# A change to a kernel

A Trainium2 kernel in Tile. Each change is traced through the code before it is run; then its result is given, and at the end why.

## The reference

~~~python
import math
import jax, jax.numpy as jnp
from jax import lax
import numpy as np
D_MODEL = 1024
BATCH = 1
SEQ = 2048
DEPTH = 1
D_MIX = D_MODEL
ATT_HEADS = 8
HEAD_DIM = 64
D_ATT = ATT_HEADS * HEAD_DIM
D_CONV = D_MIX - D_ATT
DILATED_PATTERNS = ((128, 1), (512, 4), (2048, 16))
ROPE_THETA = 500000.0
ROT_DIM = HEAD_DIM // 4
CONV_WIDTH = 31
N_MEM = 256
XATT_HEADS = 4
XATT_HEAD_DIM = D_MODEL // XATT_HEADS
D_FF = 4 * D_MODEL
D_IN = 3 * D_ATT + 2 * D_CONV
EPS = 1e-6
NEG_INF = -1e30
kernel_name = "hybrid_dilated_swa_conformer_encoder"
def rmsnorm(x, g):
    xf = x.astype(jnp.float32)
    var = jnp.mean(xf * xf, axis=-1, keepdims=True)
    return (xf * lax.rsqrt(var + EPS) * g.astype(jnp.float32)).astype(x.dtype)
def layernorm(x, g, b):
    xf = x.astype(jnp.float32)
    mu = jnp.mean(xf, axis=-1, keepdims=True)
    var = jnp.mean(jnp.square(xf - mu), axis=-1, keepdims=True)
    y = (xf - mu) * lax.rsqrt(var + EPS) * g.astype(jnp.float32) + b.astype(jnp.float32)
    return y.astype(x.dtype)
def partial_rotary(t):
    S = t.shape[1]
    half = ROT_DIM // 2
    freqs = ROPE_THETA ** (-jnp.arange(0, ROT_DIM, 2, dtype=jnp.float32) / ROT_DIM)
    ang = jnp.arange(S, dtype=jnp.float32)[:, None] * freqs[None, :]
    cos = jnp.cos(ang)[None, :, None, :]
    sin = jnp.sin(ang)[None, :, None, :]
    tf = t.astype(jnp.float32)
    x1, x2, rest = tf[..., :half], tf[..., half:ROT_DIM], tf[..., ROT_DIM:]
    rot = jnp.concatenate([x1 * cos - x2 * sin, x2 * cos + x1 * sin, rest], axis=-1)
    return rot.astype(t.dtype)
def to_strided(t, d):
    B, S = t.shape[:2]
    rest = t.shape[2:]
    t = jnp.moveaxis(t.reshape(B, S // d, d, *rest), 2, 1)
    return t.reshape(B * d, S // d, *rest)
def from_strided(t, d, B):
    N, L = t.shape[:2]
    rest = t.shape[2:]
    t = jnp.moveaxis(t.reshape(B, d, L, *rest), 1, 2)
    return t.reshape(B, L * d, *rest)
def banded_attention(q, k, v, half):
    N, L, H, Dh = q.shape
    blk = half
    nb = -(-L // blk)
    Lp = nb * blk
    pad = Lp - L
    qb = jnp.pad(q, ((0, 0), (0, pad), (0, 0), (0, 0))).reshape(N, nb, blk, H, Dh)
    kp = jnp.pad(k, ((0, 0), (blk, blk + pad), (0, 0), (0, 0)))
    vp = jnp.pad(v, ((0, 0), (blk, blk + pad), (0, 0), (0, 0)))
    def window(t):
        return jnp.concatenate(
            [t[:, i * blk:i * blk + Lp].reshape(N, nb, blk, H, Dh) for i in range(3)], axis=2)
    kb, vb = window(kp), window(vp)
    s = jnp.einsum('nbqhd,nbkhd->nbhqk', qb, kb).astype(jnp.float32) * (Dh ** -0.5)
    qpos = jnp.arange(nb)[:, None] * blk + jnp.arange(blk)[None, :]
    kpos = jnp.arange(nb)[:, None] * blk - blk + jnp.arange(3 * blk)[None, :]
    valid = ((jnp.abs(kpos[:, None, :] - qpos[:, :, None]) <= half)
             & (kpos >= 0)[:, None, :] & (kpos < L)[:, None, :])
    s = jnp.where(valid[None, :, None], s, NEG_INF)
    m = jnp.max(s, axis=-1, keepdims=True)
    p = jnp.exp(s - m)
    den = jnp.sum(p, axis=-1, keepdims=True)
    o = jnp.einsum('nbhqk,nbkhd->nbqhd', (p / den).astype(v.dtype), vb)
    lse = (m + jnp.log(den))[..., 0]
    o = o.reshape(N, Lp, H, Dh)[:, :L]
    lse = jnp.transpose(lse, (0, 1, 3, 2)).reshape(N, Lp, H)[:, :L]
    return o, lse
def dilated_sliding_attention(q, k, v):
    B = q.shape[0]
    outs, lses = [], []
    for window, d in DILATED_PATTERNS:
        half = window // (2 * d)
        o, lse = banded_attention(to_strided(q, d), to_strided(k, d), to_strided(v, d), half)
        outs.append(from_strided(o, d, B))
        lses.append(from_strided(lse, d, B))
    w = jax.nn.softmax(jnp.stack(lses, axis=0), axis=0)
    o = jnp.sum(w[..., None] * jnp.stack(outs, axis=0).astype(jnp.float32), axis=0)
    return o.astype(q.dtype)
def conformer_conv(a, g, conv_w, conv_b, ln_g, ln_b):
    u = a * jax.nn.sigmoid(g)
    C = u.shape[-1]
    u = lax.conv_general_dilated(
        u, conv_w.reshape(CONV_WIDTH, 1, C).astype(u.dtype),
        window_strides=(1,), padding=[((CONV_WIDTH - 1) // 2, (CONV_WIDTH - 1) // 2)],
        dimension_numbers=('NWC', 'WIO', 'NWC'), feature_group_count=C) + conv_b
    u = layernorm(u, ln_g, ln_b)
    return jax.nn.silu(u)
def setup_inputs(seed: int = 0) -> dict:
    key = jax.random.key(seed)
    ks = jax.random.split(key, 20)
    f32 = jnp.float32
    def w(k, shape, fan_in):
        return jax.random.normal(k, shape, f32) * (fan_in ** -0.5)
    def gain(k, shape):
        return 1.0 + 0.02 * jax.random.normal(k, shape, f32)
    return {
        "x": jax.random.normal(ks[0], (BATCH, SEQ, D_MODEL), f32),
        "mem": jax.random.normal(ks[1], (BATCH, N_MEM, D_MODEL), f32),
        "norm_mix_g": gain(ks[2], (DEPTH, D_MODEL)),
        "w_in": w(ks[3], (DEPTH, D_MODEL, D_IN), D_MODEL),
        "conv_w": w(ks[4], (DEPTH, CONV_WIDTH, D_CONV), CONV_WIDTH),
        "conv_b": 0.02 * jax.random.normal(ks[5], (DEPTH, D_CONV), f32),
        "conv_ln_g": gain(ks[6], (DEPTH, D_CONV)),
        "conv_ln_b": 0.02 * jax.random.normal(ks[7], (DEPTH, D_CONV), f32),
        "w_out": w(ks[8], (DEPTH, D_MIX, D_MODEL), D_MIX),
        "norm_x_g": gain(ks[9], (DEPTH, D_MODEL)),
        "norm_mem_g": gain(ks[10], (DEPTH, D_MODEL)),
        "w_xq": w(ks[11], (DEPTH, D_MODEL, D_MODEL), D_MODEL),
        "w_xk": w(ks[12], (DEPTH, D_MODEL, D_MODEL), D_MODEL),
        "w_xv": w(ks[13], (DEPTH, D_MODEL, D_MODEL), D_MODEL),
        "w_xo": w(ks[14], (DEPTH, D_MODEL, D_MODEL), D_MODEL),
        "norm_mlp_g": gain(ks[15], (DEPTH, D_MODEL)),
        "w_up": w(ks[16], (DEPTH, D_MODEL, D_FF), D_MODEL),
        "w_down": w(ks[17], (DEPTH, D_FF, D_MODEL), D_FF),
        "norm_final_g": gain(ks[18], (D_MODEL,)),
    }
def reference(x, mem, norm_mix_g, w_in, conv_w, conv_b, conv_ln_g, conv_ln_b, w_out,
              norm_x_g, norm_mem_g, w_xq, w_xk, w_xv, w_xo, norm_mlp_g, w_up, w_down,
              norm_final_g):
    B, S, _ = x.shape
    M = mem.shape[1]
    h = x
    for l in range(DEPTH):
        y = rmsnorm(h, norm_mix_g[l]) @ w_in[l]
        q = partial_rotary(y[..., 0:D_ATT].reshape(B, S, ATT_HEADS, HEAD_DIM))
        k = partial_rotary(y[..., D_ATT:2 * D_ATT].reshape(B, S, ATT_HEADS, HEAD_DIM))
        v = y[..., 2 * D_ATT:3 * D_ATT].reshape(B, S, ATT_HEADS, HEAD_DIM)
        att = dilated_sliding_attention(q, k, v).reshape(B, S, D_ATT)
        c0 = 3 * D_ATT
        conv = conformer_conv(y[..., c0:c0 + D_CONV], y[..., c0 + D_CONV:c0 + 2 * D_CONV],
                              conv_w[l], conv_b[l], conv_ln_g[l], conv_ln_b[l])
        h = h + jnp.concatenate([att, conv], axis=-1) @ w_out[l]
        xq = (rmsnorm(h, norm_x_g[l]) @ w_xq[l]).reshape(B, S, XATT_HEADS, XATT_HEAD_DIM)
        mn = rmsnorm(mem, norm_mem_g[l])
        xk = (mn @ w_xk[l]).reshape(B, M, XATT_HEADS, XATT_HEAD_DIM)
        xv = (mn @ w_xv[l]).reshape(B, M, XATT_HEADS, XATT_HEAD_DIM)
        sc = jnp.einsum('bshd,bmhd->bhsm', xq, xk).astype(jnp.float32) * (XATT_HEAD_DIM ** -0.5)
        pr = jax.nn.softmax(sc, axis=-1).astype(xv.dtype)
        xo = jnp.einsum('bhsm,bmhd->bshd', pr, xv).reshape(B, S, D_MODEL)
        h = h + xo @ w_xo[l]
        u = rmsnorm(h, norm_mlp_g[l]) @ w_up[l]
        h = h + jnp.square(jax.nn.relu(u)) @ w_down[l]
    return rmsnorm(h, norm_final_g)
_drawn_inputs = setup_inputs
def setup_inputs(seed=0):
    import zlib
    import numpy as np
    out = dict(_drawn_inputs(seed))
    spreads = {}
    factors = {'norm_mix_g': 5.658,
     'conv_b': 3.518,
     'conv_ln_g': 5.356,
     'conv_ln_b': 6.51,
     'norm_x_g': 8.0,
     'norm_mem_g': 8.0,
     'norm_mlp_g': 9.89,
     'norm_final_g': 8.463}
    for name, (base, spread) in spreads.items():
        noise = np.random.default_rng([zlib.crc32(name.encode()), seed]).standard_normal(out[name].shape)
        drawn = base * np.exp(spread * noise) if base else spread * noise
        out[name] = __import__('jax').numpy.asarray(drawn.astype(out[name].dtype))
    for name, factor in factors.items():
        out[name] = (out[name] * factor).astype(out[name].dtype)
    return out
~~~

## The kernel

This version passes the check below. Parts that the changes do not touch are left out, as marked.

~~~python
import math
from contextlib import ExitStack
from itertools import chain, islice
import numpy as np
import concourse.bass as bass
from concourse import mybir
from concourse.masks import make_identity
F32 = mybir.dt.float32
F32R = mybir.dt.float32r
F16 = mybir.dt.float16
BF16 = mybir.dt.bfloat16
I32 = mybir.dt.int32
# ... lines 13 to 16 left out
DRAM = bass.MemoryType.DRAM
P = 128
S = 2048
D = 1024
# ... lines 21 to 30 left out
KC = D // P
NG = S // 512
PADI = 16
ROW = 66
VW = 130
VR = 8 * VW
# ... lines 37 to 40 left out
def hybrid_layer(ctx, tc, A, out):
    nc = tc.nc
    ACT, DVE, POOL, PE = nc.scalar, nc.vector, nc.gpsimd, nc.tensor
    def pool(name, space=None, stack=ctx, side="left"):
        kw = {"reuse_waits": "tile", "side": side} if space is None else {"space": space}
        return stack.enter_context(tc.tile_pool(name=name, bufs=1, **kw))
    def dma(o, i, q=None):
        (q or nc.sync).dma_start(o, i)
    dr = pool("dram", DRAM)
# ... lines 50 to 55 left out
    def ps(kind, name, shape=(P, 512), dtype=F32):
# ... lines 57 to 60 left out
        return psp.tile(list(shape), dtype, tag=f"bank{banks[kind][n % len(banks[kind])]}", name=name)
    last = {}
    def after(stack, *names):
        for nm in names:
            if nm in last:
                stack.enter_context(tc.issue_after(last[nm].ins))
    def pinned(gen, *names):
        while True:
            with ExitStack() as st:
                after(st, *names)
                if next(gen, st) is st:
                    return
            yield
    def weave(main, *sides):
        due = [0.0] * len(sides)
        for _ in main:
            for i, (side, rate) in enumerate(sides):
                due[i] += rate
                while due[i] >= 1:
                    due[i] -= 1
                    next(side, None)
# ... lines 82 to 85 left out
    kscr = dr.tile([2, HD, H, 16, 160], F32R, name="kscr")
    qscr = dr.tile([2, HD, H, S], F32R, name="qscr")
    qfar = dr.tile([2, HD, H, 16, P], F32R, name="qfar")
    vtok = dr.tile([H // 2, 256 + S + 256, 2 * VW], F16, name="vtok")
    uscr = [dr.tile([P, 2080], F32, name=f"uscr{c}") for c in range(4)]
    xscr = [dr.tile([P, S], F32, name=f"xscr{k}") for k in range(KC)]
    cscr = [dr.tile([P, S], F32, name=f"cscr{c}") for c in range(4)]
    oscr = [dr.tile([S, 2 * ROW], F32, name=f"oscr{p}_1") for p in range(4)]
# ... lines 94 to 99 stand in the diff
    make_identity(nc, ident)
    ones = cst.tile([P, 4], F32, name="ones")
# ... lines 102 to 116 left out
    wsc = cst.tile([P, 96], F32, name="wsc")
# ... lines 118 to 120 left out
    acc2 = cst.tile([P, 112], F32, name="acc2")
# ... lines 122 to 134 left out
        for nm, key in (("norm_mix_g", "mix"), ("norm_x_g", "x"), ("norm_mlp_g", "mlp"),
                        ("conv_b", "conv_b"), ("conv_ln_g", "ln_g"), ("conv_ln_b", "ln_b")):
# ... lines 137 to 177 left out
    S_UP, S_DN, S_OUT, S_A, S_B = (bcol(i) for i in range(5))
# ... lines 179 to 207 left out
        yield from loads_ahead([one(i) for i in range(32)])
# ... lines 209 to 219 left out
    def sums_of(dst, spans, op):
        pc = ps("c", "sums")
        lo, hi = spans[0][0], spans[-1][1]
# ... lines 223 to 225 left out
    def bounds():
        t = bd[:, 32:56]
        c = [t[:, i:i + 1] for i in range(24)]
        with ExitStack() as st:
            after(st, "pe", "dve")
            sums_of((c[0], c[2], c[3], c[4], c[5]), (UPS, OUTS, AS, BS, XS), (ALU.max,) + (ALU.add,) * 4)
# ... lines 232 to 234 left out
        with ExitStack() as st:
# ... lines 236 to 238 left out
            TT(c[11], c[9], c[10], op=ALU.add)
            TS(c[12], c[11], 1024.0, None, op0=ALU.mult)
            TS(c[13], c[8], 2.0 ** 30, None, op0=ALU.mult)
# ... lines 242 to 248 stand in the diff
            TT(c[19], c[0], g2m, op=ALU.mult)
        yield
        pow2(bd[:, 0:4], bd[:, 8:12], None, 32768.0, "dve", of=t[:, 0:4])
        yield
        v = top.tile([P, 4], F32, tag="vs", name="bnd", bufs=2)
        with ExitStack() as st:
            after(st, "dve")
            pow2(bd[:, 4:5], bd[:, 12:13], None, 32768.0, of=c[4])
        yield
        pow2(bd[:, 16:19], bd[:, 20:23], None, 32768.0, "dve", of=t[:, 16:19])
        yield
        with ExitStack() as st:
            after(st, "dve")
            TS(v[:, 0:1], c[19], 1e-30, None, op0=ALU.max)
            POOL.tensor_tensor(v[:, 1:2], v[:, 0:1], mhalf, op=ALU.pow)
# ... lines 264 to 271 left out
            TS(gxm[:, 0:8], gv[:, 8:16], TX, None, op0=ALU.mult)
            TS(gxm[:, 8:16], gv[:, 16:24], TM, None, op0=ALU.mult)
# ... lines 274 to 285 stand in the diff
        DVE.tensor_tensor(t, t, sx[:, 1:2], op=ALU.mult)
        if key[0] == "a":
            c = cw[:, key[1]]
            DVE.tensor_scalar(c, c, t, None, op0=ALU.mult)
        else:
            DVE.tensor_scalar(wsc[:, n + 2:n + 3], t, 0.5 if key[0] == "g" else -0.125, None, op0=ALU.mult)
# ... lines 292 to 306 stand in the diff
        c = GV[key] + k
        return gv[:, c:c + 1]
    def rstd_col(dst, ss_ps, n, stat):
        v = stat.tile([P, 8], F32, tag="st_v", name="st_v", bufs=2)
        t = stat.tile([P, 8], F32, tag="st_t", name="st_t", bufs=2)
        DVE.tensor_scalar(v[:, :n], ss_ps, 1.0 / D, EPS, op0=ALU.mult, op1=ALU.add)
        newton_rsqrt(dst, v[:, :n], t[:, :n])
    def newton_rsqrt(dst, v, t):
        POOL.tensor_tensor(dst, v, mhalf.to_broadcast([P, v.shape[1]]), op=ALU.pow)
        DVE.tensor_tensor(t, dst, dst, op=ALU.mult)
        DVE.scalar_tensor_tensor(t, t, -0.5, v, op0=ALU.mult, op1=ALU.mult)
        DVE.scalar_tensor_tensor(dst, t, 1.5, dst, op0=ALU.add, op1=ALU.mult)
# ... lines 319 to 330 stand in the diff
    def mm3(o, lh, ll, rh, rl, first, end, more=False):
        PE.matmul(o, lh, rh, start=first, stop=False, skip_group_check=more)
        PE.matmul(o, lh, rl, start=False, stop=False, skip_group_check=more)
        last["pe"] = PE.matmul(o, ll, rh, start=False, stop=end, skip_group_check=more)
    w_in, w_out = A["w_in"][0], A["w_out"][0]
# ... lines 336 to 341 left out
    def conv_unit(c, n, alloc, u):
        acc = alloc("acc", (P, 512), f"cacc{c}_{n}")
        DVE.tensor_scalar(acc, u[:, 0:512], cw[:, c, 0:1], gain("conv_b", c), op0=ALU.mult, op1=ALU.add)
# ... lines 345 to 350 left out
    def conv_ln(n, alloc):
# ... lines 352 to 365 left out
        DVE.tensor_tensor(sm, cs[0], cs[1], op=ALU.add)
        DVE.tensor_tensor(sm, sm, cs[2], op=ALU.add)
        DVE.tensor_tensor(sm, sm, cs[3], op=ALU.add)
# ... lines 369 to 394 left out
        for c in range(4):
            th_ = alloc("hi", F16, f"lh{n}_{c}")
            tl_ = alloc("lo", F16, f"ll{n}_{c}")
            POOL.tensor_scalar(cs[c], cs[c], TC, None, op0=ALU.mult)
            ACT.copy(th_, cs[c])
            POOL.tensor_tensor(tl_, cs[c], th_, op=ALU.subtract)
# ... lines 401 to 404 left out
    wp = pool("weights")
    mems = ExitStack()
    xna = {3: pool("x3", stack=lin)}
    lp = pool("lin", stack=lin)
# ... lines 409 to 414 stand in the diff
        return xna[n].tile(list(shape), dtype, tag=f"x{part}{i}", name=name)
    def xtiles(n):
        m = 2 if n < 2 else 4
        for i in range(KC // m):
            for part, dst in (("h", XH_), ("l", XL_)):
                j = i if n < 2 else 2 * (n - 2) + i
                t = xpool(part, j, n if n < 2 else 3, f"x{part}{i}_{n}", (P, m, 512), F16)
                for e in range(m):
                    dst[m * i + e, n] = t[:, e]
    def load_nat(sp, src, name, bufs=10):
        t = [sp.tile([P, 512], F32, tag="nat", name=f"{name}_{e}", bufs=bufs) for e in range(2)]
        for e in range(2):
            dma(t[e], src[:, 512 * e:512 * e + 512])
# ... lines 428 to 442 stand in the diff
            DVE.tensor_reduce(acc2[:, 72 + int(name[1]):73 + int(name[1])], ss[:, 0:n], axis=AX.X, op=ALU.add)
        rstd_col(r[:, 0:n], ss[:, 0:n], n, sp)
        return r
    def xprep(sp, n):
        xtiles(n)
        nat = [load_nat(sp, A["x"][0, 512 * n + P * j:512 * n + P * (j + 1), :], f"xn{n}_{j}") for j in range(4)]
        r = rstd_nat(sp, nat, f"x{n}")
        rb = ps("c", f"rb{n}")
        bcast_rows(rb, r, 4)
        rbs = sp.tile([P, 512], F32, tag="rbs", name=f"rbs{n}", bufs=1)
        ACT.copy(rbs, rb)
        yield
        for k in range(KC):
# ... lines 456 to 467 left out
        return lp.tile(list(shape), dtype, tag="t2", name=name, bufs=8)
    def memory(sp):
        nat = [load_nat(sp, A["mem"][0, P * j:P * (j + 1), :], f"mn{j}") for j in range(2)]
        mh, ml = ([xpool(q, i, 3, f"m{q}{i}", (P, 4, NMEM)) for i in range(2)] for q in "hl")
        for k2 in range(KC // 2):
# ... lines 473 to 477 left out
            for e in range(2):
# ... lines 479 to 481 left out
                ACT.activation(hv, src, AF.Copy, scale=gain("mem", k))
                DVE.scalar_tensor_tensor(lv, src, gain("mem", k), f(hv), op0=ALU.mult, op1=ALU.subtract)
        r = rstd_nat(sp, nat, "m")
# ... lines 485 to 487 left out
        rbm = sp.tile([P, 2, NMEM], F32, tag="rbm", name="rbm")
        for q in range(2):
            ACT.activation(rbm[:, q], rb[:, 0:NMEM], AF.Copy, scale=-1.0 / 16.0)
        yield
        cnt = [0]
        def wtiles(name, shape=(P, 8, P)):
# ... lines 494 to 501 stand in the diff
            raw, hi, lo = wtiles(name, shape)
            dma(raw, src)
            ACT.copy(hi, raw)
            DVE.tensor_tensor(lo, raw, f(hi), op=ALU.subtract)
            return hi, lo
        def proj(w, name, th, tl):
            for j in range(KC):
                wh, wl = split(wcols(w, j * P), f"{name}{j}")
                pt = ps("mm", f"p{name}{j}")[:, 0:256]
                for k in range(KC):
                    mm3(pt, wh[:, k, :], wl[:, k, :], mh[k // 4][:, k % 4, :], ml[k // 4][:, k % 4, :],
                        k == 0, k == KC - 1)
                hv, lv = th[j // 4][:, j % 4, :], tl[j // 4][:, j % 4, :]
                ACT.copy(hv, pt)
# ... lines 516 to 519 left out
        def turned_w(j):
            raw, whi, wlo = wtiles(f"xq{j}")
# ... lines 522 to 537 left out
        for h in range(XH):
            wt, wts = wts, []
            for k2 in range(4):
# ... lines 541 to 547 left out
                ev = t2(f"ea{h}{k2}")
                DVE.tensor_tensor(ev, pt, rbm.rearrange("p q m -> p (q m)"), op=ALU.mult)
                q_ = sp.tile([P, 512], BF16, tag="junk", name="junk", bufs=1)
# ... lines 551 to 561 left out
        for j in range(2):
            wts.append(rows_w(j))
            yield
        for h in range(XH):
            wt, wts = wts, []
            for mc in range(2):
                for nh in range(2):
# ... lines 569 to 574 left out
                            e == 0, e == 1)
                    ev = t2(f"eb{h}{mc}{nh}")
# ... lines 577 to 583 stand in the diff
                    wts.append(rows_w(2 * h + 2 + mc))
                    yield
            yield
    def run(gens, steps):
        live = list(zip(gens, steps))
        while live:
            for g in list(live):
                for _ in range(g[1]):
                    if next(g[0], live) is live:
                        live.remove(g)
                        break
    def linear(wh, wl, n):
        pt = ps("mm", "lin")
        drain(linear_steps(pt, wh, wl, n))
        return pt
    def linear_steps(pt, wh, wl, n):
        for k in range(KC):
            mm3(pt, wh[:, k, :], wl[:, k, :], XH_[k, n], XL_[k, n], k == 0, k == KC - 1)
# ... lines 602 to 631 stand in the diff
                for _ in linear_steps(pt, wh, wl, n):
                    if fine:
                        yield
                if x == "g":
                    sig[n] = t2(f"sig{c}_{n}")
                    ACT.activation(sig[n], pt, AF.Tanh, scale=wcol((x, c), 2))
                else:
                    u = t2(f"u{c}_{n}")
                    last["dve"] = DVE.scalar_tensor_tensor(u, sig[n], 1.0, pt, op0=ALU.add, op1=ALU.mult)
                    dma(uscr[c][:, 15 + 512 * n:15 + 512 * (n + 1)], u)
                yield
        return unit("g", 3 * DATT + DCONV + c * P), unit("a", 3 * DATT + c * P)
    def vscale():
        for pr in range(4):
# ... lines 646 to 655 left out
            with ExitStack() as st:
# ... lines 657 to 662 left out
                POOL.tensor_tensor(v[:, 1:2], v[:, 0:1], mhalf, op=ALU.pow)
                DVE.tensor_scalar(v[:, 2:3], v[:, 1:2], VT, None, op0=ALU.mult)
                DVE.tensor_scalar(vmul[:, pr:pr + 1].bitcast(I32), v[:, 2:3].bitcast(I32), 0x7F800000, None,
                                  op0=ALU.bitwise_and)
# ... lines 667 to 682 stand in the diff
                pc = ps("c", f"vbc{g}{e}")
                bcast_rows(pc, vmul[:, 2 * g + e:2 * g + e + 1], 1)
            DVE.tensor_tensor(raw, raw, pc[:, 0:P].unsqueeze(1).to_broadcast([P, KC, P]), op=ALU.mult)
# ... lines 686 to 691 stand in the diff
            pt = ps("mm", f"v{g}_{t}")[:, 0:256]
# ... lines 693 to 698 stand in the diff
            ACT.activation(st[:, :, 0:HD], p3, AF.Copy, scale=1.0 / VT)
            last["dve"] = DVE.scalar_tensor_tensor(st[:, :, HD + 2:VW], p3, 1.0 / VT, st[:, :, 0:HD], op0=ALU.mult,
# ... lines 701 to 707 stand in the diff
        while p < P:
            h, d = divmod(c * P + p, 48)
            m = min(48 - d, P - p)
            o.append((p, h, 16 + d, m))
            p += m
        return o
    def lin_qk(isq, c):
        base = 0 if isq else DATT
# ... lines 716 to 722 stand in the diff
                    v[:, k, base:base + DATT].rearrange("p (h d) -> p h d", d=HD)[:, :, 0:16])
            yield
            yield from wscale(raw, key)
            yield
# ... lines 727 to 740 stand in the diff
                t.append(t2(f"rope{i}_{nm}{n}"))
                dma(t[i], A["rope"][i, :, 512 * n:512 * (n + 1)])
            return t
        nxt = rope(0)
# ... lines 745 to 753 left out
        for n in range(NG):
# ... lines 755 to 762 left out
            if n + 1 < NG:
                nxt = rope(n + 1)
# ... lines 765 to 796 left out
    def ln_tiles(pl):
        def alloc(role, dtype, name, shape=(P, 512)):
            if role[:3] == "col":
                return pl.tile(list(shape), F32, tag="cl_" + role, name=name)
            if role[:2] == "cs":
                return pl.tile(list(shape), F32, tag="u" if role[2] < "2" else "acc", name=name, bufs=2)
            return pl.tile(list(shape), dtype, tag="vr", name=name, bufs=2)
        return alloc
    def conv_units(pl, n, cs=(0, 1, 2, 3), ahead=True):
        def alloc(role, shape, name):
            return pl.tile(list(shape), F32, tag=role, name=name, bufs=2)
# ... lines 808 to 810 left out
        for i, c in enumerate(cs):
            nxt = conv_load(cs[i + 1], n, alloc) if ahead and i + 1 < len(cs) else None
            yield from conv_unit(c, n, alloc, u)
            u = nxt or (conv_load(cs[i + 1], n, alloc) if i + 1 < len(cs) else None)
    def conv(pl, n):
        yield from pinned(conv_units(pl, n), "dve")
        yield from conv_ln(n, ln_tiles(pl))
    def both(*gens):
        for _ in zip(*gens):
# ... lines 820 to 826 stand in the diff
            dma(vtok[:, t0:t0 + 256].rearrange("r (q x) e -> q r (x e)", q=64), zb)
        for c in range(4):
            dma(uscr[c][:, 0:15], zero[:, 0:15])
            dma(uscr[c][:, 15 + S:2080], zero[:, 0:17])
    with ExitStack() as st:
        sp = pool("stage", stack=st)
        setup0()
        mg = memory(sp)
        next(mg)
        next(mg)
        setup()
        run([mg, chain(xprep(sp, 0), xprep(sp, 1))], (3, 1))
        alln = tuple(range(NG))
        banks["mm"] = (0, 1, 2, 5, 6)
# ... lines 841 to 847 stand in the diff
        drain(later)
    mems.close()
    scp = pool("scan", stack=early, side="right")
    edges()
    vsc = vscale()
    scn = chain(scan(scp), bounds())
    with ExitStack() as st:
# ... lines 855 to 861 stand in the diff
        lbv = pool("lin_v", stack=st)
# ... lines 863 to 871 stand in the diff
    aq = pool("att_q", side="right")
    mask = pool("mask", side="right").tile([P, 6 * 256 + P], F32, name="mask")
    dma(mask, A["masks"])
    wk = pool("att_work", side="right")
    wk.tile([P, 144], F32, name="wpad")
    def att_probs(pat, m, so, dst, mn):
        nk = dst.shape[1]
        last["dve"] = DVE.tensor_tensor_reduce(dst, so, mask[:, 256 * m:256 * m + nk], 1.0, 3e38, ALU.add, ALU.min, mn)
        last["act"] = ACT.activation(dst, dst, AF.Exp, bias=mn, scale=-1.0)
    def att_turn(sm):
# ... lines 882 to 885 left out
        pl = wk.tile([P, 4, P], F16, tag="pl", name="pl", bufs=3)
        ACT.copy(ph, pt)
        DVE.tensor_tensor(pl, pt, ph, op=ALU.subtract)
# ... lines 889 to 1036 left out
    def att_units(p, far, then):
# ... lines 1038 to 1115 left out
        nxt = None if far else load_keys(0, p)
        for pr in range(H // 2):
            K = [load_keys(2 * pr + hh, p, hh) for hh in range(2)] if far else None
            o0 = aq.tile([P, 4, 2, ROW], F32, tag="o0", name=f"o0_{p}{pr}", bufs=2)
            tail = []
            for hh in range(2):
                h = 2 * pr + hh
                if far:
                    k, q_ = keys, K[hh][1]
# ... lines 1125 to 1128 left out
                else:
                    k, q_ = nxt
                    qs = (q_, turned(h, p, q_))
                for pat in order:
# ... lines 1133 to 1137 left out
                    if not far and pat == 0 and h < H - 1:
                        nxt = load_keys(h + 1, p)
# ... lines 1140 to 1142 left out
    def att(p, far=None):
# ... lines 1144 to 1151 left out
        for i, u in enumerate(chain(att_units(p, far, then), (None,) * 2)):
# ... lines 1153 to 1155 left out
            if a:
                next(a)
            with ExitStack() as st:
                if far and a:
                    after(st, "pe")
                for g in b if far and i == 50 else b[:1]:
                    if g:
                        next(g, None)
            next(comb, None)
            yield
            a, b = u, (b[1:] if i < 50 else []) + [a]
        for _ in comb:
# ... lines 1168 to 1186 stand in the diff
    qlow = low_parts(kq, 512, 2, "ql")
    with ExitStack() as st:
        p2_ = pool("att_far", stack=st, side="right")
# ... lines 1190 to 1196 stand in the diff
        def ln_alloc(role, dtype, name, shape=(P, 512)):
            if role[:3] == "col":
                return top.tile(list(shape), F32, tag="cl_" + role, name=name)
            if role in ("cs0", "cs1"):
                if not c01:
                    c01.append(aq.tile([P, 2, 512], F32, tag="ld", name="lc01"))
                return c01[0][:, int(role[2])]
            if role in ("cs2", "cs3", "sum"):
                return aq.tile(list(shape), F32, tag={"cs2": "cth", "cs3": "ctl", "sum": "cat"}[role], name=name)
# ... lines 1206 to 1214 stand in the diff
    wq = pool("w_post", side="right")
    xp_ = pool("post_x")
# ... lines 1217 to 1220 left out
    def tmp(name, bufs=4, dtype=F32, shape=(P, 512)):
        return pp.tile(list(shape), dtype, tag="tmp", name=name, bufs=bufs)
    def xquad(q, j, name):
        return xp_.tile([P, 4, 512], F16, tag=f"x{q}{j}", name=name)
    def ytile(q, k, name, dtype=F16):
        return yp.tile([P, 512], dtype, tag=f"y{q}{k}", name=name)
    def add_sq(hsl, ssum, first):
# ... lines 1228 to 1256 left out
    def resid_linear(load, rhs, korder, resid, hs, ssum, scale, gains, y, name, steps=False, wide=False):
# ... lines 1258 to 1344 left out
        for _ in range(3):
# ... lines 1346 to 1353 left out
        ACT.activation(rsb, rb, AF.Copy, scale=K_UP)
# ... lines 1355 to 1410 left out
    def last_mlp(hs, y, rsb):
# ... lines 1412 to 1428 left out
        def hidden(fg, c):
            wh, wl = wpost(wcols(w_up, fg * 512 + c * P), f"u{p}{fg}_{c}", S_UP)
# ... lines 1431 to 1446 left out
        def parts(rs_, c):
            r, j = rs_[c], c % 2
            lo, hi = r[:, 0:256], r[:, 256:512]
# ... lines 1450 to 1471 left out
        def quarter(fg, z, h):
            t = room(2 * z + h, f"b{fg}{z}{h}")
            dma(t, wcols(w_down, 512 * h, 512, (4 * fg + 2 * z, 4 * fg + 2 * z + 2)))
            return t
# ... lines 1476 to 1482 stand in the diff
        def seven(fg, b, first):
            left, right = slice(0, 256), slice(256, 512)
            half = {"A11": A1, "S3": S3, "S4": S4, "A12": [x[:, :, left] for x in A2], "A22": [x[:, :, right] for x in A2]}
# ... lines 1486 to 1489 left out
            for n, (key, w, pts, more, t0, c0) in enumerate((
# ... lines 1491 to 1494 left out
                wh, wl = piece(w, f"d{p}{fg}_{n}") if n else first
# ... lines 1496 to 1504 left out
        for fg in range(FG - 1):
            b = {4: room(4, "b")}
            for c in range(4):
# ... lines 1508 to 1511 left out
                if c == 3:
                    first = piece(b[0, 0], f"d{p}{fg}_0")
# ... lines 1514 to 1522 left out
        ws = [[wpost(wcols(w_down, 512 * c, 512, (4 * fg + 2 * z, 4 * fg + 2 * z + 2)), f"d{p}{fg}_{c}{z}", S_DN, (P, 2, 512))
               for z in range(2)] for c in range(2)]
        ss = top.tile([P, 8], F32, tag="fin", name="fin")
        for t in range(4):
            for c in range(2):
                pt = ps("tr", "dn")
                for k in range(4):
                    wh, wl = ws[c][k // 2]
                    mm3(pt, *(x[:, k, P * t:P * t + P] for x in hh), wh[:, k % 2], wl[:, k % 2], k == 0, k == 3)
                a = row(t)[:, 512 * c:512 * c + 512]
                DVE.scalar_tensor_tensor(a, pt, K_DN, a, op0=ALU.mult, op1=ALU.add)
                ACT.activation(tmp("sq"), a, AF.Square, accum_out=ss[:, 2 * t + c:2 * t + c + 1])
            sq = top.tile([P, 1], F32, tag="fsq", name="fsq", bufs=2)
            DVE.tensor_tensor(sq, ss[:, 2 * t:2 * t + 1], ss[:, 2 * t + 1:2 * t + 2], op=ALU.add)
# ... lines 1537 to 1542 left out
    for p in range(NG):
        main = post(p)
        if p == 0:
# ... lines 1546 to 1553 stand in the diff
            cg = conv(cv, p + 1)
            if p == 0:
# ... lines 1556 to 1562 stand in the diff
def _constants():
    q = np.arange(P)[:, None]
    big = np.float32(BIG)
# ... lines 1566 to 1587 left out
def kernel(**inputs):
# ... lines 1589 to 1602 left out
    for i, (shape, dtype) in enumerate(_OUTS):
        dt = _mybir.dt.from_np(_np.dtype(dtype))
        outs.append(nc.dram_tensor(f"out_{i}_dram", shape, dt, kind="ExternalOutput").ap())
# ... lines 1606 to 1610 left out
~~~

## The check

Each version is built for the chip and then run in the instruction-level simulator with its race detector on. The run must end, and the outputs must be finite and agree with the reference within bounds. A version can fail by a data race, a semaphore race, a deadlock, NaN or inf, wrong values, a read of memory that it has not written, or a refusal by the build. The simulator fills memory that was never written with NaN and refuses most reads of bytes that still belong to an earlier tile. Tile gives a tile its slot at its first write; tiles of one tag take their slots in the order in which the code first writes them, while other ready work may be reordered; a deadlock over slots is found when the kernel is built.

## Change 1, to the kernel above

~~~diff
--- before.py
+++ after.py
@@ -94,6 +94,8 @@
     ofar = [dr.tile([2, S, ROW], F32, name=f"oscr{p}_2") for p in range(4)]
     cath = [dr.tile([P, S], F16, name=f"cath{k}") for k in range(KC)]
     catl = [dr.tile([P, S], F16, name=f"catl{k}") for k in range(KC)]
+    gscr = [dr.tile([P, 2, 8, P], F16, name=f"gscr{i}") for i in range(8)]
+    vscr = dr.tile([P, 2, 8, 256], F16, name="vscr")
     ascr = dr.tile([XH // 2, P, KC, 2 * NMEM], F32, name="ascr")
     bscr = dr.tile([KC, P, KC, P], F32, name="bscr")
     ident = cst.tile([P, P], F32, name="ident")
@@ -242,7 +244,7 @@
             TT(c[16], c[12], c[13], op=ALU.max)
             DVE.scalar_tensor_tensor(c[14], c[13], 512.0, c[12], op0=ALU.mult, op1=ALU.add)
             DVE.scalar_tensor_tensor(c[14], c[14], c[2], c[5], op0=ALU.mult, op1=ALU.add)
-            DVE.scalar_tensor_tensor(c[14], c[4], 4.0, c[14], op0=ALU.mult, op1=ALU.add)
+            DVE.scalar_tensor_tensor(c[14], c[4], 16.0, c[14], op0=ALU.mult, op1=ALU.add)
             TS(c[15], c[14], 3.0, None, op0=ALU.mult)
             TT(c[17], c[15], g2x, op=ALU.mult)
             TT(c[18], c[15], g2m, op=ALU.mult)
@@ -274,12 +276,10 @@
         yield
     tiles_scaled = {}
     def wscale(raw, key):
-        if key in tiles_scaled:
-            yield
-            return
         n = tiles_scaled[key] = 4 * len(tiles_scaled)
         q = lp.tile([P, 1024], BF16, tag="wjunk", name="wjunk")
-        ACT.activation(q, raw.rearrange("p a b -> p (a b)"), AF.Square, accum_out=wsc[:, n + 3:n + 4])
+        w = raw.rearrange("p a b -> p (a b)")
+        DVE.tensor_tensor_reduce(q, w, w, 1.0, 0.0, ALU.mult, ALU.max, wsc[:, n + 3:n + 4])
         yield
         pow2(wsc[:, n:n + 1], wsc[:, n + 1:n + 2], wsc[:, n + 3:n + 4], 32768.0, "pe", "dve")
         t = wsc[:, n + 1:n + 2]
@@ -292,15 +292,13 @@
     def wcol(key, i):
         n = tiles_scaled[key] + i
         return wsc[:, n:n + 1]
-    def wsplit16(raw, key, name, lo_eng=None, views=None):
-        hi = wp.tile([P, 8, P], F16, tag="whi", name=f"whi_{name}", bufs=2)
-        lo = wp.tile([P, 8, P], F16, tag="wlo", name=f"wlo_{name}", bufs=2)
-        s = wcol(key, 0)
-        ACT.activation(raw, raw, AF.Copy, scale=s)
-        for of, to in views or ((lambda t: t,) * 2,):
-            ACT.copy(to(hi), of(raw))
-            (lo_eng or DVE).tensor_tensor(to(lo), of(raw), to(hi), op=ALU.subtract)
-        return hi, lo
+    def wsplit_views(raw, scale, name, views):
+        t = wp.tile([P, 2, 8, P], F16, tag="ws", name=f"ws_{name}", bufs=2)
+        ACT.activation(raw, raw, AF.Copy, scale=scale)
+        for of, to in views:
+            ACT.copy(to(t[:, 0]), of(raw))
+            DVE.tensor_tensor(to(t[:, 1]), of(raw), to(t[:, 0]), op=ALU.subtract)
+        return t
     def gain(key, k):
         if key == "mem":
             return gm[:, k:k + 1]
@@ -319,12 +317,13 @@
     def bcast_rows(dst_ps, col, n):
         for j in range(n):
             PE.transpose(dst_ps[:, j * P:(j + 1) * P], col[:, j:j + 1].to_broadcast([P, P]), ident)
-    def wsplit2(wp, raw, name, scale, bufs=2, shape=(P, 8, P)):
-        hi = wp.tile(list(shape), F16, tag="whi", name=f"whi_{name}", bufs=bufs)
-        lo = wp.tile(list(shape), F16, tag="wlo", name=f"wlo_{name}", bufs=bufs)
-        ACT.activation(hi, raw, AF.Copy, scale=scale)
-        DVE.scalar_tensor_tensor(lo, raw, scale, hi, op0=ALU.mult, op1=ALU.subtract)
-        return hi, lo
+    def wsplit2(wp, raw, name, scale, shape=(P, 8, P)):
+        t = wp.tile([P, 2, *shape[1:]], F16, tag="ws", name=f"ws_{name}", bufs=2)
+        ACT.activation(t[:, 0], raw, AF.Copy, scale=scale)
+        DVE.scalar_tensor_tensor(t[:, 1], raw, scale, t[:, 0], op0=ALU.mult, op1=ALU.subtract)
+        return t
+    def two(t):
+        return t[:, 0], t[:, 1]
     def wcols(w, c0, n=P, rows=None):
         v = w.rearrange("(k p) m -> p k m", p=P)
         return v[:, :, c0:c0 + n] if rows is None else v[:, rows[0]:rows[1], c0:c0 + n]
@@ -409,6 +408,7 @@
     lp.tile([P, 496], F32, name="lpad")
     xna.update({n: pool(f"x{n}", stack=early, side="right") for n in (0, 1)})
     xna[2] = pool("x2", stack=mems, side="right")
+    mwp = pool("memw", stack=mems, side="right")
     XH_ = {}
     XL_ = {}
     def xpool(part, i, n, name, shape=(P, 2, 512), dtype=F32R):
@@ -428,15 +428,19 @@
         return t
     def nat_cols(t, k):
         return t[k // 4][:, (k % 4) * P:(k % 4 + 1) * P]
-    def sumsq(sp, t, ss, j, n):
+    def sumsq(sp, t, ss, j, n, dve):
         for e in range(2):
             q = sp.tile([P, 512], BF16, tag="junk", name="junk", bufs=1)
-            ACT.activation(q, t[e], AF.Square, accum_out=ss[:, n * e + j:n * e + j + 1])
+            o = ss[:, n * e + j:n * e + j + 1]
+            if dve:
+                DVE.tensor_tensor_reduce(q, t[e], t[e], 1.0, 0.0, ALU.mult, ALU.add, o)
+            else:
+                ACT.activation(q, t[e], AF.Square, accum_out=o)
     def rstd_nat(sp, nat, name):
         n = len(nat)
         ss = sp.tile([P, 8], F32, tag="ss", name=f"ss{name}", bufs=2)
         for j in range(n):
-            sumsq(sp, nat[j], ss, j, n)
+            sumsq(sp, nat[j], ss, j, n, name in ("x2", "x3"))
         r = sp.tile([P, 4], F32, tag="rs", name=f"rs{name}", bufs=2)
         DVE.tensor_tensor(ss[:, 0:n], ss[:, 0:n], ss[:, n:2 * n], op=ALU.add)
         if name[0] == "x":
@@ -494,8 +498,8 @@
             i = cnt[0] % 4
             cnt[0] += 1
             if i < 2:
-                return [wp.tile(list(shape), dt, tag=t, name=f"m{t}_{name}", bufs=2)
-                        for t, dt in (("raw", F32), ("whi", F32R), ("wlo", F32R))]
+                return [pl.tile(list(shape), dt, tag=t, name=f"m{t}_{name}", bufs=b)
+                        for pl, t, dt, b in ((wp, "raw", F32, 3), (mwp, "whi", F32R, 2), (mwp, "wlo", F32R, 2))]
             return [xpool(q, j, 2, f"m{q}{j}_{name}", shape, dt)
                     for q, j, dt in (("h", i - 2, F32), ("h", i, F32R), ("l", i, F32R))]
         def split(src, name, shape=(P, 8, P)):
@@ -577,7 +581,7 @@
                     ACT.activation(ev, pt, AF.Copy, scale=rmem[:, mc:mc + 1])
                     q_ = sp.tile([P, 512], BF16, tag="junk", name="junk", bufs=1)
                     i_ = 56 + 4 * h + 2 * mc + nh
-                    ACT.activation(q_, ev, AF.Square, accum_out=acc2[:, i_:i_ + 1])
+                    DVE.tensor_tensor_reduce(q_, ev, ev, 1.0, 0.0, ALU.mult, ALU.max, acc2[:, i_:i_ + 1])
                     dma(bscr[4 * nh:4 * nh + 4, :, 2 * h + mc, :].rearrange("m p c -> p m c"),
                         ev.rearrange("p (m c) -> p m c", c=P))
                 if h < XH - 1:
@@ -602,30 +606,38 @@
             if k < KC - 1:
                 yield
     def pipeline(*units):
-        for _ in range(4):
-            next(units[0])
-        for _ in range(3 if len(units) > 1 else 0):
-            next(units[1])
+        def go(i, n=1):
+            for _ in range(n if i < len(units) else 0):
+                next(units[i])
+        for i, n in enumerate((4, 3, 1)):
+            go(i, n)
         for i, u in enumerate(units):
-            if i + 1 < len(units):
-                next(units[i + 1])
-            if i + 2 < len(units):
-                next(units[i + 2])
-            nxt = units[i + 2] if i + 2 < len(units) else iter(())
+            go(i + 1)
+            go(i + 3)
             for j, _ in enumerate(u):
                 if j == 0:
-                    next(nxt, None)
+                    go(i + 2)
                 yield
-            next(nxt, None)
+            go(i + 2)
     def glu(c, ns, fine=False):
         sig = {}
         def unit(x, c0):
-            raw = wp.tile([P, 8, P], F32, tag="raw", name=f"raw_{x}{c}{ns[0]}", bufs=2)
-            dma(raw, wcols(w_in, c0))
-            yield
-            yield from wscale(raw, (x, c))
-            yield
-            wh, wl = wsplit16(raw, (x, c), f"{x}{c}{ns[0]}", lo_eng=POOL)
+            again = (x, c) in tiles_scaled
+            if not again:
+                raw = wp.tile([P, 8, P], F32, tag="raw", name=f"raw_{x}{c}{ns[0]}", bufs=3)
+                dma(raw, wcols(w_in, c0))
+            yield
+            if again:
+                w = wp.tile([P, 2, 8, P], F16, tag="raw", name=f"wr_{x}{c}{ns[0]}", bufs=3)
+                dma(w, gscr[2 * c + (x == "a")])
+                yield
+            else:
+                yield from wscale(raw, (x, c))
+            yield
+            if not again:
+                w = wsplit2(wp, raw, f"{x}{c}{ns[0]}", wcol((x, c), 0))
+                dma(gscr[2 * c + (x == "a")], w)
+            wh, wl = two(w)
             yield
             for n in ns:
                 pt = ps("mm", "lin")
@@ -667,16 +679,20 @@
                 DVE.reciprocal(v[:, 3:4], vmul[:, pr:pr + 1])
                 DVE.scalar_tensor_tensor(vinv[:, pr:pr + 1], v[:, 3:4], VT, sx[:, 1:2], op0=ALU.mult, op1=ALU.mult)
             yield
-    def lin_v(g, ns):
+    def lin_v(g, ns, again=False, fine=False):
         raws = []
-        for e in range(2):
-            raws.append(wp.tile([P, 8, P], F32, tag="raw", name=f"raw_v{g}{e}", bufs=2))
+        for e in range(0 if again else 2):
+            raws.append(wp.tile([P, 8, P], F32, tag="raw", name=f"raw_v{g}{e}", bufs=3))
             dma(raws[e], wcols(w_in, 2 * DATT + 256 * g + P * e))
         yield
-        yield
-        yield
-        wh = lbv.tile([P, 8, 256], F16, tag="wvh", name=f"wvh{g}{ns[0]}")
-        wl = lbv.tile([P, 8, 256], F16, tag="wvl", name=f"wvl{g}{ns[0]}")
+        if again:
+            wv = lbv.tile([P, 2, 8, 256], F16, tag="wv", name=f"wvr{g}")
+            dma(wv, vscr)
+        yield
+        yield
+        if not again:
+            wv = lbv.tile([P, 2, 8, 256], F16, tag="wv", name=f"wv{g}")
+        wh, wl = two(wv)
         for e, raw in enumerate(raws):
             with ExitStack() as st:
                 after(st, "pe")
@@ -686,6 +702,8 @@
             es = slice(e * P, (e + 1) * P)
             ACT.copy(wh[:, :, es], raw)
             POOL.tensor_tensor(wl[:, :, es], raw, wh[:, :, es], op=ALU.subtract)
+        if not again and ns[-1] < NG - 1:
+            dma(vscr, wv)
         yield
         for t in range(4 * ns[0], 4 * ns[-1] + 4):
             n, j = divmod(t, 4)
@@ -693,6 +711,8 @@
             for k in range(KC):
                 sl = slice(j * P, (j + 1) * P)
                 mm3(pt, XH_[k, n][:, sl], XL_[k, n][:, sl], wh[:, k, :], wl[:, k, :], k == 0, k == KC - 1)
+                if fine and k % 2 and k < KC - 1:
+                    yield
             st = lbv.tile([P, 4, VW], F16, tag="vst", name=f"vst{g}_{t}", bufs=6)
             POOL.memset(st[:, :, HD:HD + 2], 1.0)
             p3 = pt.rearrange("p (h d) -> p h d", d=HD)
@@ -701,7 +721,7 @@
                                                    op1=ALU.subtract)
             dma(vtok[2 * g:2 * g + 2, 256 + P * t:256 + P * (t + 1)].rearrange("r t e -> t r e"),
                 st.rearrange("p (r h) e -> p r (h e)", r=2))
-            if t % 2:
+            if fine or t % 2:
                 yield
     def segs(c):
         o, p = [], 0
@@ -716,7 +736,7 @@
         nm = f"{'q' if isq else 'k'}{c}"
         key = ("q" if isq else "k", c)
         v = w_in.rearrange("(k p) m -> p k m", p=P)
-        raw = wp.tile([P, 8, P], F32, tag="raw", name=f"raw_{nm}", bufs=2)
+        raw = wp.tile([P, 8, P], F32, tag="raw", name=f"raw_{nm}", bufs=3)
         if c == "r":
             for k in range(KC):
                 dma(raw[:, k, :].rearrange("p (h j) -> p h j", j=16),
@@ -727,14 +747,14 @@
             views = [(lambda t, x=x: t.rearrange("p k (h x j) -> p k h x j", x=2, j=8)[:, :, :, x, :],
                       lambda t, x=x: t[:, :, x * 64:(x + 1) * 64].rearrange("p k (j h) -> p k h j", h=H))
                      for x in range(2)]
-            hi, lo = wsplit16(raw, key, nm, views=views)
+            hi, lo = two(wsplit_views(raw, wcol(key, 0), nm, views))
         else:
             for p, h, d, m in segs(c):
                 dma(raw[:, :, p:p + m], v[:, :, base + h * HD + d:base + h * HD + d + m])
             yield
             yield from wscale(raw, key)
             yield
-            hi, lo = wsplit16(raw, key, nm, lo_eng=POOL)
+            hi, lo = two(wsplit2(wp, raw, nm, wcol(key, 0)))
         def rope(n):
             t = []
             for i in range(2 if c == "r" else 0):
@@ -820,7 +840,7 @@
             yield
         drain(*gens)
     def edges():
-        zrow = wp.tile([64, 1, VR], F16, tag="raw", name="zrow", bufs=2)
+        zrow = wp.tile([64, 1, VR], F16, tag="raw", name="zrow", bufs=3)
         DVE.memset(zrow, 0.0)
         zb = zrow.to_broadcast([64, 4, VR])
         for t0 in (0, 256 + S):
@@ -841,7 +861,7 @@
         early01 = (0, 1)
         units = list(chain(glu(0, early01), glu(1, early01)))
         units += [lin_qk(isq, c) for c in ("r", 0, 1, 2) for isq in (False, True)]
-        steps = pipeline(*units, *glu(2, early01), lin_v(0, alln), *glu(3, early01), lin_v(1, alln))
+        steps = pipeline(*units, *glu(2, early01), lin_v(0, alln), *glu(3, early01), lin_v(1, early01))
         next(steps)
         later = chain(xprep(sp, 2), xprep(sp, 3))
         weave(islice(steps, 7), (later, 2.5))
@@ -855,7 +875,7 @@
         lbk = pool("lin_k", stack=st)
         cu = pool("conv0", stack=st)
         conv0 = pinned(conv_units(cu, 0, (0, 1), False), "dve")
-        weave(islice(steps, 31), (vsc, 0.42), (conv0, 0.58), (scn, 0.4))
+        weave(islice(steps, 31), (vsc, 0.42), (conv0, 0.58), (scn, 0.75))
         drain(vsc, conv0)
         next(steps)
     with ExitStack() as st:
@@ -863,9 +883,8 @@
         cu = pool("conv0b", stack=st)
         conv0 = pinned(conv_units(cu, 0, (2, 3), False), "dve")
         weave(islice(steps, 4), (scn, 1))
-        weave(islice(steps, 8), (conv0, 1), (scn, 1))
-        weave(islice(steps, 4), (scn, 1))
-        weave(steps, (conv0, 2.2), (scn, 2))
+        weave(islice(steps, 12), (conv0, 1.2), (scn, 1))
+        weave(steps, (conv0, 1), (scn, 2))
         drain(conv0, scn)
     early.close()
     kq = pool("att_keys", side="right")
@@ -1168,19 +1187,19 @@
             yield
     turn_w = [0]
     def wpost(src, name, scale, shape=(P, 8, P)):
-        raw = wp.tile(list(shape), F32, tag="raw", name=f"raw_{name}", bufs=2)
+        raw = wp.tile(list(shape), F32, tag="raw", name=f"raw_{name}", bufs=3)
         dma(raw, src)
         n = turn_w[0]
         turn_w[0] += 1
-        return wsplit2(wq if n % 4 > 1 else wp, raw, name, scale, shape=shape)
+        return two(wsplit2(wq if n % 4 > 1 else wp, raw, name, scale, shape=shape))
     wout = {}
     def ahead(m):
-        raw = wp.tile([P, 8, P], F32, tag="raw", name=f"raw_o0{m}", bufs=2)
+        yield
+        raw = wp.tile([P, 8, P], F32, tag="raw", name=f"raw_o0{m}", bufs=3)
         dma(raw, wcols(w_out, m * P))
         yield
         yield
-        yield
-        wout[m] = wsplit2(wp, raw, f"o0{m}", S_OUT)
+        wout[m] = two(wsplit2(wp, raw, f"o0{m}", S_OUT))
         turn_w[0] += 1
         yield
     banks.update(mm=(0, 1), S=(3, 4), T=(5, 6), O=(7, 2), c="T")
@@ -1190,7 +1209,8 @@
         p2_.tile([P, 16, 144], F32R, tag="k3", name="k3", bufs=2)
         qlow3 = low_parts(p2_, 1024, 2, "ql3")
         p2_.tile([P, 176], F32, name="farpad")
-        rest = pinned(pipeline(*(u for c in range(4) for u in glu(c, (2, 3), True)), ahead(0), ahead(1)), "pe")
+        lbv = pool("far_v", stack=st)
+        rest = pinned(pipeline(lin_v(1, (2, 3), True, True), *(u for c in range(4) for u in glu(c, (2, 3), True)), ahead(0), ahead(1)), "pe")
         for _ in range(38):
             next(rest)
         c01 = []
@@ -1206,9 +1226,9 @@
             return t2(name, dtype)
         ln0 = pinned(conv_ln(0, ln_alloc), "pe", "dve")
         first = pinned(att(0, p2_), "pe")
-        weave(islice(first, 50), (ln0, 0.33), (rest, 0.75))
+        weave(islice(first, 50), (ln0, 0.33), (rest, 1.0))
         drain(ln0)
-        weave(islice(first, 74), (rest, 0.75))
+        weave(islice(first, 74), (rest, 1.0))
         drain(rest)
     lin.close()
     banks.update(mm=(0, 1, 2), O=(7,))
@@ -1476,7 +1496,7 @@
         def piece(w, name):
             n = turn_w[0]
             turn_w[0] += 1
-            return wsplit2(wq if n % 4 > 1 else wp, w, name, S_DN, shape=(P, 2, 512))
+            return two(wsplit2(wq if n % 4 > 1 else wp, w, name, S_DN, shape=(P, 2, 512)))
         def sums(b):
             for o, x, y_ in ((b[0, 0], b[0, 1], b[0, 0]), (b[4], b[1, 1], b[0, 0]), (b[0, 1], b[1, 1], b[0, 1])):
                 DVE.tensor_tensor(o, x, y_, op=ALU.subtract)
@@ -1546,8 +1566,8 @@
             dsc = scan_down(pp)
             banks.update(S=(3,), m3=(4,))
             main_ = pinned(main, "pe")
-            weave(islice(main_, 4), (first, 2))
-            weave(islice(main_, 8), (first, 0.5))
+            weave(islice(main_, 4), (first, 2), (dsc, 1))
+            weave(islice(main_, 8), (first, 0.5), (dsc, 1))
             drain(first)
         sides = []
         if p + 1 < NG:
@@ -1556,7 +1576,7 @@
                 cg = chain(pinned(islice(cg, 8), "pe"), cg)
             sides = [(att(p + 1), 0.95), (cg, 0.6)]
         if p == 0:
-            weave(islice(main, 9), (dsc, 4), *sides)
+            weave(islice(main, 18), (dsc, 1.25), *sides)
             drain(dsc)
         weave(main, *sides)
         drain(*(g for g, _ in sides))
~~~

### Trace

1. Inventory, in diff order.
- DRAM: `gscr` (8 tiles [P,2,8,P] F16) and `vscr` ([P,2,8,256] F16).
- `bounds`: factor 4.0 becomes 16.0 on `c[4]`.
- `wscale`: early return gone; ACT sum of squares becomes a DVE reduce with max.
- `wsplit16` becomes `wsplit_views`; `wsplit2` returns one `ws` tile, `two` splits it.
- Pool `memw` on the right in `mems`; `sumsq` has a DVE branch for x2 and x3.
- `wtiles`: raw has 3 slots, whi and wlo move to `mwp`. The `bscr` row statistic becomes a max.
- `pipeline` loads three units ahead; `glu` and `lin_v` have reload paths; `lin_qk`, `edges`, `wpost`, `ahead` and `piece` follow.
- Unit list: `lin_v(1, early01)`; its other half goes to the far block with pool `far_v`.
- Weave rates: scn 0.75; one weave of 12 steps with conv0 at 1.2; rest at 1.0; dsc spread over main.

2. Is `tensor_tensor_reduce(q, w, w, 1.0, 0.0, ALU.mult, ALU.max, wsc[...])` legal and sufficient? `att_probs` uses the same operand order with 3e38 as the start of a min, so 0.0 starts a max of squares. Both inputs are the same SBUF tile, so they start in one quadrant and the hang the Trainium skill describes under "VectorE: DVE Perf Modes" does not arise. The accumulator is F32. A scale from the largest square keeps |w| times scale near or below 32768, under the fp16 limit, if `pow2` truncates; its body is left out.

3. `c[4]` is now a sum of row maxima over 16 columns. Four heads add, and |sum|² ≤ 4 times the sum of squares, so factor 16 still covers an element bound. `S_B` needs only the largest element, which the sum covers. The final bound loosens nothing visibly unsafe.

4. `wsplit2` computes `raw*scale - hi` with a power-of-two scale, equal to the old two-stage form. Size: [P,2,8,P] F16 is 4096 B; (P,2,512) gives [P,2,2,512], also 4096 B. Shapes match for `wh[:, k, :]`. `wsplit_views` applies the old slices to `t[:, 0]` and `t[:, 1]`.

5. Pipeline by hand. Start: unit 0 gets 4 steps, unit 1 gets 3, unit 2 gets 1. Trip i: `go(i + 1)` is its step 4 (split), `go(i + 3)` its step 1 (load), then two steps of i+2. Unit i+2 has 3 steps when trip i+1 begins, and gets its fourth there. `ahead` has exactly four yields, and `go` past the end does nothing.

6. Do raw slots run out? Numbering: glu 0 and 1 are units 0–3, lin_qk 4–11, glu2 12–13, lin_v(0) 14, glu3 15–16, lin_v(1) 17. At i=11: 12 is split, then 13, v0e0, v0e1 are live: 3. At i=12: 13 is split, 15 loads: 3. At i=13: v0 is split, 16 loads: 2. At i=14: 15 is split, v1e0 and v1e1 join 16: 3. `zrow` arrives with two raws pending: 3. On far reloads `w` lives through its matmuls: i-2, i-1, i make 3. No cycle is found.

7. Who writes `gscr` and `vscr` before the reload? Every `glu(c, early01)` writes `gscr[2*c + (x == "a")]`; `lin_v(1, early01)` has `ns[-1]` = 1 < 3 and writes `vscr`, while `lin_v(0, alln)` does not. All steps are run before `early.close()`. Both are tracked tiles, read later in program order.

8. Are v tokens 1024–2047 of heads 4–7 written before `att(0, p2_)` reads them? In fine mode each t yields 3+1 times; 8 t give 32 steps, and `for _ in range(38)` precedes the attention. The last `vtok` DMA is therefore traced first. `lbv` is rebound before the generator runs. This closes.

9. Space: wp loses 4 KiB net, `memw` adds 16 KiB, `far_v` adds about 14 KiB. Totals need lines left out. `dsc` is spread over 12+18 main steps and drained after main step 30 instead of 21; whether `post` reads the w_down scale before that is in left-out lines, open.

10. Conv weaving beside the early pipeline. `conv_units(cu, 0, (2, 3), False)` has ahead False, so `conv_load(3)` is traced only after conv unit 2 ends. That load reads `uscr[3]` for n=0 with its halo, thus columns written by `dma(uscr[c][:, 15 + 512*n:...], u)` of glu(3) for n=0 and n=1. Which order holds in the new schedule?

11. Main steps after the lin_k block: the pipeline gives 8 steps for units 0–3, then 31+1=32 for eight lin_qk units at 4 each. Then glu2 has 4, lin_v(0) has 16/2=8, glu3 has 4, and lin_v(1) now 4. The old code wove 4 without conv0 (until `uscr[2]` exists), 8 with conv0 at rate 1, 4 without conv0 (exactly glu3), then the rest. The new `weave(islice(steps, 12), (conv0, 1.2), ...)` advances conv0 through glu3.

12. By hand: after main step k of the 12, conv0 has about 1.2k steps: k=7 gives 8, k=8 gives 9, k=9 gives 10, k=10 gives 12, k=12 gives 14. `uscr[3]` gets n=0 at k=11 and n=1 at k=12, as unit "a" follows unit "g". The steps of `conv_unit` are left out. The first block pairs two units with 31·0.58 ≈ 18 steps, which suggests 8 or 9 per unit, and the removed window gave unit 2 exactly 8. With that count `conv_load(3)` is traced at k=8 or 9, before either write of `uscr[3]`.

13. What orders them then? Tile derives dependencies from program order: a load traced earlier has no write to wait for, and the later DMA waits for it. Only the edge zeros in columns 0–14 exist. The load therefore reads DRAM bytes never written. If a unit took 14 or more steps, the load would come late enough; the printed lines do not settle that count.

14. Weighing. Slots, reloads, the vtok order and the new reductions hold. The riskiest place is `conv_load(3)`, now traced inside the window that produces `uscr[3]`; the removed pause matched that dependency. Next come the space totals and the spread dsc, neither decidable here. The forecast is a read of unwritten scratch, met while the early linear part runs, with moderate confidence because the unit's step count is unseen.

Verdict before the run: it reads memory that it has not written, or goes out of bounds (chance of passing: 40 in 100).

### Result

The version produced NaN or inf.

~~~text
NonfiniteError: uscr3_74 has 67456 nan elements, 97.23247232472325%
~~~

## Trying a fix

Step 13, with steps 10 to 12, found this. `uscr3_74` is `uscr[3]`: 67456 is 128·527, and 97.23247232472325% makes the read 128·542, so only the 15 edge columns of that conv window were written. The repair restores the pause over glu3.

~~~diff
--- before.py
+++ after.py
@@ -884,5 +884,6 @@
         conv0 = pinned(conv_units(cu, 0, (2, 3), False), "dve")
         weave(islice(steps, 4), (scn, 1))
-        weave(islice(steps, 12), (conv0, 1.2), (scn, 1))
+        weave(islice(steps, 8), (conv0, 1), (scn, 1))
+        weave(islice(steps, 4), (scn, 1))
         weave(steps, (conv0, 1), (scn, 2))
         drain(conv0, scn)
~~~

Conv unit 2 again gets 8 steps beside lin_v(0), then conv0 rests for glu3's 4 steps. Both `uscr[3]` writes that the window needs are then traced before `conv_load(3)`. scn keeps its 12 steps. The remaining conv steps run beside lin_v(1) or in the drain. Tile order or slots may shift slightly; a later fault, such as the spread dsc, may still have been hidden. Chance of passing: 81 in 100.

The patched version passed the check.

The run confirms the restored pause; the patched version was not run on a chip. The patch cures the fault: both `uscr[3]` writes are now traced ahead of the load. It gives up the overlap of conv0 with glu3 that the 12-step window added. That 8 conv0 steps stop short of `conv_load(3)` rested on the left-out body of `conv_unit`; the run bears it out. The other printed lines show no further place to mend.

## Why change 1 failed

Tile draws dependencies from the order in which the code's generators trace accesses, so a load traced before a write does not wait for it. Before the change, `weave(islice(steps, 4), (scn, 1))` held conv0 still until glu3 had traced both writes. A chip would be harmed too (not run): the DMA would fetch whatever the DRAM scratch held, and the convolution's first window for those channels would be wrong.

The trace in hindsight. The cause was right, and the read of unwritten scratch that step 14 forecast took place. Only the kind named in the verdict differs from the report, since the check gave NaN, the simulator's fill for unwritten bytes. Steps 10 to 13 decided it. The two runs narrow step 12's open count: the load falls before main step 11 in the failing version and after 8 conv0 steps in the patched version, so conv0 yields 8 to 10 times before `conv_load(3)`, counting any yield in the left-out lines of `conv_units`. Step 13's "Only the edge zeros in columns 0–14 exist" holds for the window alone: `edges()` also zeroes columns 2063 to 2079, outside it. One count of step 12 is off by one: in floating point `due` stands just below 2 at k=10, so conv0 has 11 steps there, not 12. The forecast does not turn on it, but the upper end of 10 yields does. Step 9's `dsc` doubt is closed only so far as the patched version passes.

To carry over. When a change moves the order in which two generators are traced, such as a weave rate or window, count the trace step at which one generator reads a tile and the step at which the other writes it, because Tile makes a read wait only for writes traced before it.
